# A change to a kernel

A Trainium2 kernel in raw Bass. Each change is traced through the code before it is run; then its result is given, and at the end why.

## The inputs

From the reference program:

~~~python
D_MODEL = 2048
BATCH = 1
SEQ = 256
DEPTH = 1
DEC_BATCH = 8
DEC_SEQ = 1
PAST_LEN = 1024
PAGE_SIZE = 128
H_R = 4
DK_R = 256
DV_R = 256
W_R = H_R * DV_R
CHUNK = 128
ROPE_BASE = 10000.0
GN_EPS = 1e-6
H_F = 8
D_F = 128
W_F = H_F * D_F
Q_BLOCK = 128
D_FF = -(-8 * D_MODEL // (3 * 256)) * 256
D_PLE = 256
LN_EPS = 1e-5
ALPHA = (2.0 * DEPTH) ** 0.25
BETA = (8.0 * DEPTH) ** -0.25
IN_SIZES = (H_R * DK_R, H_R * DK_R, H_R * DV_R, H_R * DV_R, W_F, W_F, W_F, H_F, D_MODEL, D_MODEL)
N_IN = sum(IN_SIZES)
kernel_name = 'hybrid_retention_fox_decoder_step'
~~~

The reference program's inputs, by name, type and shape:

~~~text
x_prompt: float32 [1, 256, 2048]
x_sample: float32 [8, 1, 2048]
state_ret: float32 [1, 8, 4, 256, 256]
cache_k: float32 [1, 80, 128, 8, 128]
cache_v: float32 [1, 80, 128, 8, 128]
cache_logf: float32 [1, 80, 128, 8]
page_table: int32 [8, 8]
p_prompt: float32 [1, 1, 256, 256]
p_sample: float32 [1, 8, 1, 256]
ln_emb_g: float32 [2048]
ln_emb_b: float32 [2048]
w_in: float32 [1, 2048, 11272]
b_f: float32 [1, 8]
gn_g: float32 [1, 4, 256]
w_ret_proj: float32 [1, 1024, 2048]
w_fox_proj: float32 [1, 1024, 2048]
w_out: float32 [1, 2048, 2048]
ln1_g: float32 [1, 2048]
ln1_b: float32 [1, 2048]
w1: float32 [1, 2048, 5632]
w3: float32 [1, 2048, 5632]
w2: float32 [1, 5632, 2048]
w_pg: float32 [1, 2048, 2048]
w_pe: float32 [1, 256, 2048]
ln2_g: float32 [1, 2048]
ln2_b: float32 [1, 2048]
~~~

## The kernel

This version passes the check below. Parts that the changes do not touch are left out, as marked.

~~~python
from contextlib import ExitStack
import numpy as np
import concourse.bass as bass
from concourse import mybir
F32 = mybir.dt.float32
F32R = mybir.dt.float32r
I32 = mybir.dt.int32
ALU = mybir.AluOpType
ACT = mybir.ActivationFunctionType
AX = mybir.AxisListType
ds = bass.ds
P = 128
RING = 4
AHEAD = 3
PAGES = 4
# ... lines 16 to 27 left out
VALUE_AT = (27, 31, 35, 39)
# ... lines 29 to 31 left out
def due(c, at):
    return STARTS.index(c - at) if c - at in STARTS else None
# ... lines 34 to 36 left out
def shape_constants(SEQ, DEC, PAST, H_R):
# ... lines 38 to 52 left out
    parts = {
        "ident": np.eye(P), "eps": np.tile([[1e-5, 1e-6]], (P, 1)), "le": le, "ones": ones, "gt": gt,
# ... lines 55 to 58 left out
    at, where = 0, {}
# ... lines 60 to 64 left out
    def __init__(self, src, rhs, kt0, n_kt, acc, first, last, ready=None):
        self.src, self.rhs, self.kt0, self.n_kt = src, rhs, kt0, n_kt
        self.acc, self.first, self.last, self.ready = acc, first, last, ready
class Phase:
# ... lines 69 to 72 left out
        self.per = [sum(c.first for c in chunks if c.acc == a) for a in (0, 1)]
# ... lines 74 to 76 left out
    def number(self, it, j):
        return it * len(self.chunks) + (self.chunk0 + j)
    def group(self, it, j):
        acc = self.chunks[j].acc
        before = sum(c.first for c in self.chunks[:j + 1] if c.acc == acc) - 1
# ... lines 82 to 84 left out
class Chain:
    def __init__(self, eng, sem):
        self.eng, self.sem, self.base, self.n = eng, sem, 0, 0
    def step(self, ins):
        self.n += 1
        ins.then_inc(self.sem, 1)
        self.eng.wait_ge(self.sem, self.base + self.n)
    def enter(self, it, per):
        self.start, self.per = self.base + self.n, per
# ... lines 94 to 99 left out
def layer_kernel(nc, a, where, gammas, dims):
    D, SEQ, DEC, NPG, NPOOL, H_R, H_F, D_FF = (dims[k] for k in ("D", "SEQ", "DEC", "NPG", "NPOOL", "H_R", "H_F", "D_FF"))
    T = SEQ + DEC
    DT = D // P
# ... lines 104 to 109 left out
    with ctx:
# ... lines 111 to 114 left out
        made = {}
        def place(name, shape, dt, at=None):
            size = int(np.prod(shape[1:])) * 4
            if at is None:
                at, top[0] = top[0], (top[0] + size + 31) // 32 * 32
            assert at % 32 == 0 and at + size <= slab_bytes, (name, at, size)
            made[name] = (at, size)
            return nc.alloc_sbuf_tensor_at(name, shape, dt, offset=base + at)
        def after(name):
            return (made[name][0] + made[name][1] + 31) // 32 * 32
# ... lines 125 to 129 left out
        orT_hi = place("orT_hi", [P, 8, T], F32R)
# ... lines 131 to 138 left out
        page = place("page", [P, PAGES, 1024], F32)
# ... lines 140 to 147 left out
        stateT = place("stateT", [P, H_R, 2, 256], F32, at=(made["cst"][0] + where["mask"][0] * 4 + 31) // 32 * 32)
# ... lines 149 to 151 left out
        pT_hi = place("pT_hi", [P, 2, T], F32R)
# ... lines 153 to 177 left out
        ptab = place("ptab", [1, DEC * NPG], I32)
        ptabP = place("ptabP", [DEC * NPG, 1], I32)
        stat = place("stat", [P, 64], F32)
        small = place("small", [P, 4, 64], F32)
        softs = place("softs", [P, 24], F32)
        def const(name, rows=P):
            at, n = where[name]
            return cst[0:rows, at:at + n]
        ident = const("ident")
# ... lines 187 to 219 left out
        assert after("vr8") <= made["page"][0]
        mix_hi = place("mix_hi", [P, DT, T], F32R, at=made["stateS"][0])
        mix_lo = place("mix_lo", [P, DT, T], F32R, at=after("mix_hi"))
        usum = place("usum", [P, 2, T], F32, at=after("mix_lo"))
        assert after("usum") <= made["cst"][0]
        uT = place("uT", [P, DT, T], F32, at=region)
        side = place("side", [P, DT, T], F32, at=after("uT"))
        assert after("side") <= made["stateS"][0]
        x1_hi = place("x1_hi", [P, DT, T], F32R, at=made["orT_hi"][0])
        x1_lo = place("x1_lo", [P, DT, T], F32R, at=after("x1_hi"))
        assert after("x1_lo") <= region
        scr = made["hT_hi"][0]
        lnsq = place("lnsq", [P, 2, 4, T], F32, at=scr)
        rstd = place("rstd", [P, T], F32, at=after("lnsq"))
        sgt = place("sgt", [P, 2, T], F32, at=after("rstd"))
        gact = place("gact", [P, 2, T], F32, at=after("sgt"))
        stF = place("stF", [P, 2, 2, 2, 256], F32, at=after("gact"))
        vbc = place("vbc", [P, H_R, 256], F32, at=after("stF"))
# ... lines 238 to 249 stand in the diff
        acc = [ctx.enter_context(nc.psum_tensor(f"acc{i}", [P, 2, 512], F32)) for i in range(2)]
        X = ctx.enter_context(nc.psum_tensor("X", [P, 4, 512], F32))
        q_rows = nc.dram_tensor("q_rows", [DEC, 1024], F32, kind="Internal").ap()
        v_rows = nc.dram_tensor("v_rows", [DEC, 1024], F32, kind="Internal").ap()
        def sem(name):
            return ctx.enter_context(nc.semaphore(name))
        raw_in = [sem(f"raw_in{i}") for i in range(RING)]
        st_in = [sem(f"st_in{i}") for i in range(2)]
        st_stored = [sem(f"st_stored{i}") for i in range(2)]
        x_in = [sem(f"x_in{i}") for i in range(5)]
        page_in = [sem(f"page_in{i}") for i in range(PAGES)]
        names = """hi_made lo_made multiplied act_step dve_step ident_in cst_in parrows_in wff_in bf_in ptab_in p_in
          cst_par xn_made xn_act_made xn_scale xs_var x_std xT_ps lf_made wff_hi wff_made side_ps h_made h_hi h_lo ln_std lsg_abs lsg_ln logf_made
          p_hi p_made past_in past_made decay_ps f_evac f_q_sb q_stored f_ktok_ps f_ktok_sb f_score_ps f_score_sb f_exp
          f_prob f_probT_ps f_probT_sb f_vtok_ps f_vtok_sb f_o_ps f_o_hi f_o_lo f_store_k f_store_v f_decay lfd_made
          snew_ps snew_made bias_made r_evac r_rope r_kd_ps r_ps1 r_kd_sb r_st_sb r_v_ps r_v_sb r_o_ps r_o_sb r_s_ps
          r_s_sb r_sum_ps r_cen r_sq r_std r_y r_hi r_lo r_store_s r_store_v q_in page_used sc_made
          soft_ps dg_made sm_made ex_made es_made probT_made pv_ps ov_made vb_in st_scaled
# ... lines 268 to 274 stand in the diff
        def piece(w, col, kt0, n_kt):
            def src(it):
                return w[kt0 * P:(kt0 + n_kt) * P, ds(col(it), NC)].rearrange("(t p) n -> p t n", p=P)
# ... lines 278 to 286 left out
        RQ, RK, RV, RG, FQ, FK, FV, FF = (1024 * i for i in range(8))
        GR = FF + H_F
        GF = GR + D
# ... lines 290 to 293 left out
        def heads(order, per, ready=None):
# ... lines 295 to 300 left out
        phKV = Phase(plan, 2, heads([FK, FV], 512))
# ... lines 302 to 329 left out
        def _(sp):
            sp.dma_start(xtok[0:DEC, 2, :], a["x_sample"]).then_inc(x_in[4], 16)
            for t in range(2):
                for half in range(2):
                    cols = slice(half * 1024, half * 1024 + 1024)
                    sp.dma_start(xtok[:, t, cols], a["x_prompt"][t * P:(t + 1) * P, cols]).then_inc(x_in[t * 2 + half], 16)
            sp.wait_ge(x_in[2], 16)
            def load(ph, it, j):
                c, n = ph.chunks[j], ph.number(it, j)
                src = c.src(it)
                sp.wait_ge(S["lo_made"], n + 1)
                sp.sem_inc(S["sp_step"], 1)
                sp.dma_start(raw[:, j % RING, 0:c.n_kt, :], src).then_inc(raw_in[j % RING], 16)
# ... lines 343 to 346 left out
            for j in range(len(phQ.chunks)):
                load(phQ, 0, j)
                if j == RING - 1:
                    sp.dma_start(wff[:, :, :], a["w_in"][:, FF:FF + H_F].rearrange("(t p) n -> p t n", p=P)).then_inc(S["wff_in"], 16)
                    sp.dma_start(ptok[:, 0:2, :], a["p_prompt"].rearrange("(t p) d -> p t d", p=P)).then_inc(S["p_in"], 16)
                    sp.dma_start(ptok[0:DEC, 2, :], a["p_sample"]).then_inc(S["p_in"], 16)
                    sp.dma_start(bf[:, :], a["b_f"].rearrange("(o n) -> o n", o=1).partition_broadcast(P)).then_inc(S["bf_in"], 16)
                    sp.dma_start(cst[:, n_first:n_const], a["shape_constants"][:, n_first:n_const]).then_inc(S["cst_in"], 16)
            for ph in (phKV, phR, phG):
# ... lines 356 to 367 left out
            for j in range(len(phLast.chunks)):
                load(phLast, 0, j)
            for i in range(8):
# ... lines 371 to 378 stand in the diff
            return it * n_body + (c0 + j // RING + 1)
        def split_hi(act, ph, it, j):
            n, s, k = ph.number(it, j), j % RING, ph.n_kt(j)
            act.wait_ge(raw_in[s], slot_uses(ph, it, j) * 16)
            act.wait_ge(S["multiplied"], n + 1)
            nc.scalar.activation(whi[:, s, 0:k, :], raw[:, s, 0:k, :], ACT.Copy).then_inc(S["hi_made"], 1)
        def split_lo(dve, ph, it, j):
            n, s, k = ph.number(it, j), j % RING, ph.n_kt(j)
            dve.wait_ge(S["hi_made"], n + 1)
            nc.vector.tensor_tensor(wlo[:, s, 0:k, :], raw[:, s, 0:k, :], whi[:, s, 0:k, :].bitcast(F32),
                                    ALU.subtract).then_inc(S["lo_made"], 1)
        def group_done(eng, ph, it, j):
            eng.wait_ge(S["multiplied"], ph.number(it, j) + (RING + 1))
        def side_ahead(split, eng, j):
            if j < len(phPE.chunks):
                split(eng, phPE, 0, j)
            else:
                split(eng, phP, 0, j - len(phPE.chunks))
# ... lines 397 to 399 left out
        def _(pe):
            mm, tr = nc.tensor.matmul, nc.tensor.transpose
            pe.wait_ge(S["ident_in"], 16)
            pe.wait_ge(S["parrows_in"], 16 * 7)
            tr(X[:, 0, 0:104], prow[0:104, :], ident[0:104, 0:104]).then_inc(S["cst_par"], 1)
            def h_tiles(k0, k1):
                for k in range(k0, k1):
# ... lines 407 to 416 left out
                    tr(X[:, b, SEQ:T], xtok[0:DEC, 2, k * P:(k + 1) * P], ident[0:DEC, 0:DEC]).then_inc(S["xT_ps"], 1)
# ... lines 418 to 437 left out
            def multiply(ph, it, j):
                c, n, s = ph.chunks[j], ph.number(it, j), j % RING
                xh, xl = c.rhs
                if c.first:
                    pe.wait_ge(free[c.acc], ph.group(it, j) + 1)
# ... lines 443 to 777 left out
            def token_rows(q, t, k0, n_k):
                n, b = (P, P, DEC)[t], (q * 3 + t) % 4
                if q * 3 + t >= 4:
                    pe.wait_ge(S["tok_made"], q * 3 + t - 3)
                for k in range(k0, k0 + n_k):
                    last = tr(X[0:n, b, k * P:(k + 1) * P], uT[:, q * 4 + k, t * P:t * P + n], ident)
                last.then_inc(S["tok_ps"], 1)
# ... lines 785 to 794 left out
            pe.wait_ge(S["u_made"], 9)
            pe.wait_ge(S["tok_made"], 12)
            for t in range(3):
# ... lines 798 to 827 stand in the diff
            link = Chain(act, S["act_step"])
            act.dma_start(cst[:, 0:n_first], a["shape_constants"][:, 0:n_first]).then_inc(S["ident_in"], 16)
            for n, name in enumerate(("ln_emb_g", "ln_emb_b", "ln1_g", "ln1_b", "ln2_g", "ln2_b")):
# ... lines 831 to 833 left out
            eps_ln, eps_gn = const("eps")[:, 0:1], const("eps")[:, 1:2]
            act.wait_ge(x_in[4], 16)
            xs, rest = xtok[0:DEC, 2, :], h32[0:DEC, 0:8, :].rearrange("p k t -> p (k t)")[:, 0:D]
            link.step(A(rest, xs, ACT.Copy, accum_out=stat[0:DEC, 50:51]))
            link.step(A(stat[0:DEC, 51:52], stat[0:DEC, 50:51], ACT.Copy, scale=-1.0 / D))
            link.step(A(rest, xs, ACT.Square, bias=stat[0:DEC, 51:52], accum_out=stat[0:DEC, 52:53]))
            A(stat[0:DEC, 42:43], stat[0:DEC, 52:53], ACT.Sqrt, bias=eps_ln[0:DEC, :], scale=1.0 / D).then_inc(S["xs_var"], 1)
            act.wait_ge(S["ln_std"], 1)
            A(stat[:, 40:41], stat[:, 33:34], ACT.Sqrt, bias=eps_ln).then_inc(S["x_std"], 1)
            act.wait_ge(S["xn_scale"], 1)
            for q in range(4):
                if q == 2:
                    act.wait_ge(S["ln_std"], 2)
                    A(stat[:, 41:42], stat[:, 35:36], ACT.Sqrt, bias=eps_ln).then_inc(S["x_std"], 1)
                A(xtok[:, 0, q * 512:(q + 1) * 512], xtok[:, 0, q * 512:(q + 1) * 512], ACT.Identity, bias=stat[:, 48:49], scale=stat[:, 44:45])\
                    .then_inc(S["xn_act_made"], 1)
            for k in range(DT):
# ... lines 851 to 853 left out
                A(hT_hi[:, k, :], h32[:, k, :], ACT.Copy).then_inc(S["h_hi"], 1)
            act.wait_ge(S["wff_in"], 16)
            A(wff_hi[:, :, :], wff[:, :, :], ACT.Copy).then_inc(S["wff_hi"], 1)
            def side_hi():
                act.wait_ge(S["side_ps"], 2)
                A(pT_hi[:, :, :], X[:, 2:4, 0:T], ACT.Copy).then_inc(S["p_hi"], 1)
            def forget_logs():
                act.wait_ge(S["lsg_abs"], 1)
                link.step(A(stat[:, 0:16], stat[:, 0:16], ACT.Exp, scale=-1.0))
                link.step(A(small[0:8, 3, 0:8], small[0:8, 3, 0:8], ACT.Exp, scale=-1.0))
                A(stat[:, 0:16], stat[:, 0:16], ACT.Ln, bias=1.0)
                A(small[0:8, 3, 0:8], small[0:8, 3, 0:8], ACT.Ln, bias=1.0).then_inc(S["lsg_ln"], 1)
            def fox_values(it):
# ... lines 867 to 869 left out
                A(vtok[:, :, :], X[:, 0:2, :], ACT.Copy).then_inc(S["f_vtok_sb"], 1)
                A(vs8[:, :], X[0:DEC, 2, :], ACT.Copy).then_inc(S["f_vtok_sb"], 1)
            def fox_result(it):
# ... lines 873 to 879 stand in the diff
                    A(scx[:, :, :], scx[:, :, :], ACT.Exp).then_inc(S["ex_made"], 1)
            for j in range(len(phQ.chunks)):
                split_hi(act, phQ, 0, j + AHEAD)
# ... lines 883 to 886 left out
                if phQ.chunks[j].last:
                    group_done(act, phQ, 0, j)
                    i0, ac = j // 4 * 2, phQ.chunks[j].acc
                    A(qT8[:, i0:i0 + 2, :], acc2(ac), ACT.Copy, scale=QS).then_inc(free[ac], 1)
                    act.wait_ge(free[ac], phQ.group(0, j) + 2)
                    A(qS[:, i0:i0 + 2, :], qT8[:, i0:i0 + 2, SEQ:T], ACT.Copy).then_inc(S["f_evac"], 1)
            for it in range(phKV.iters):
                for j in range(len(phKV.chunks)):
                    split_hi(act, phKV, it, j + AHEAD)
                    if phKV.chunks[j].last:
                        dst, src_s, i0 = ((kT4, kS, 0), (kT4, kS, 2), (vT4, vS, 0), (vT4, vS, 2))[j // 4]
                        group_done(act, phKV, it, j)
                        ac = phKV.chunks[j].acc
                        A(dst[:, i0:i0 + 2, :], acc2(ac), ACT.Copy).then_inc(free[ac], 1)
                        act.wait_ge(free[ac], phKV.group(it, j) + 2)
                        A(src_s[:, it * 4 + i0:it * 4 + i0 + 2, :], dst[:, i0:i0 + 2, SEQ:T], ACT.Copy).then_inc(S["f_evac"], 1)
                    if it == 0 and j == 0:
                        act.wait_ge(S["f_ktok_ps"], 1)
                        A(q8[:, :, :], X[0:DEC, 2:4, :], ACT.Copy).then_inc(S["f_q_sb"], 1)
# ... lines 906 to 909 left out
                    if j == 9:
# ... lines 911 to 913 left out
                        A(ktok[:, :, :], X[:, 0:2, :], ACT.Copy).then_inc(S["f_ktok_sb"], 1)
                        A(ks8[:, :], X[0:DEC, 2, :], ACT.Copy).then_inc(S["f_ktok_sb"], 1)
# ... lines 916 to 922 left out
                    if j == 14:
                        act.wait_ge(S["f_probT_ps"], it + 1)
                        A(probT4[:, :, :], X[:, :, 0:3 * P], ACT.Copy).then_inc(S["f_probT_sb"], 1)
                    sample_step(phKV.number(it, j))
            def ret_result(it, i):
                act.wait_ge(S["r_y"], it * 2 + i + 1)
                k = (it * 2 + i) * 2
                A(orT_hi[:, k:k + 2, 0:SEQ], oR[:, i, :, :], ACT.Copy).then_inc(S["r_hi"], 1)
            for it in range(phR.iters):
                for j in range(len(phR.chunks)):
# ... lines 933 to 942 left out
                    if phR.chunks[j].last and j >= 16:
# ... lines 944 to 946 left out
                        if g < 2:
                            A(rv2[:, g, :, :], acc2(ac), ACT.Copy).then_inc(free[ac], 1)
                            act.wait_ge(free[ac], phR.group(it, j) + 2)
                            A(rvS[:, it * 2 + g, :, :], rv2[:, g, :, SEQ:T], ACT.Copy)
                        else:
# ... lines 952 to 955 left out
                            A(sgS[:, it * 2 + g - 2, :, :], sg2[:, g - 2, :, SEQ:T], ACT.Copy).then_inc(S["r_evac"], 1)
# ... lines 957 to 970 left out
                    if j == 24:
# ... lines 972 to 976 left out
                        A(vtok2[:, :, :, :].rearrange("p h t c -> p h (t c)"), X[:, 1:3, :], ACT.Copy).then_inc(S["r_v_sb"], 1)
                        A(vr8[:, :], X[0:DEC, 0, :], ACT.Copy).then_inc(S["r_v_sb"], 1)
                    if j == 25:
# ... lines 980 to 982 left out
                        A(oR[:, :, :, :].rearrange("p h e t -> p h (e t)"), X[:, 1:3, :], ACT.Copy).then_inc(S["r_o_sb"], 1)
# ... lines 984 to 999 left out
            for it in range(phG.iters):
                for j in range(len(phG.chunks)):
# ... lines 1002 to 1012 left out
                    if c == LAST_STATE + 5:
                        act.wait_ge(S["own_ps"], 4)
                        A(small[:, 2, 0:32], X[:, 1, 0:32], ACT.Sqrt, bias=eps_gn, scale=1.0 / 256.0).then_inc(S["t_std"], 1)
                    if c == LAST_STATE + 7:
                        act.wait_ge(S["t_or"], 1)
                        A(orT_hi[:, :, SEQ:T], orS[:, :, :, :].rearrange("p h e b -> p (h e) b"), ACT.Copy).then_inc(S["t_hi"], 1)
            for j in range(len(phYR.chunks)):
                split_hi(act, phYR, 0, j + AHEAD)
                sample_step(phYR.number(0, j))
                if j == 11:
                    act.wait_ge(S["t_of"], 1)
                    A(ofT_hi[:, :, SEQ:T], small[:, 0, :].rearrange("p (h b) -> p h b", h=H_F), ACT.Copy).then_inc(S["t_hi"], 1)
            act.wait_ge(S["st_ps"], DEC + 1)
            with act.Fori(0, phYF.iters) as it:
                for j in range(len(phYF.chunks)):
                    split_hi(act, phYF, it, j + AHEAD)
                    if phYF.chunks[j].last:
                        act.wait_ge(S["mix_made"], it * 2 + (j // 2 + 1))
                        k = it * 4 + j // 2 * 2
                        A(mix_hi[:, ds(k, 2), :], gate[:, ds(k, 2), 0, :], ACT.Copy).then_inc(S["mix_hi_made"], 1)
# ... lines 1033 to 1035 left out
            def square(q):
# ... lines 1037 to 1039 left out
                A(lnsq[:, q % 2, :, :], uT[:, q * 4:q * 4 + 4, :], ACT.Square).then_inc(S["sq_made"], 1)
            def deviation():
                act.wait_ge(S["lnv_ps"], 4)
                A(rstd[:, :], X[:, 1, 0:T], ACT.Sqrt, bias=eps_ln, scale=1.0 / D).then_inc(S["lnstd_made"], 1)
# ... lines 1044 to 1048 left out
            def side_out(j):
                group_done(act, phPE, 0, j)
                ac = phPE.chunks[j].acc
                A(side[:, j * 2:j * 2 + 2, :], acc2(ac), ACT.Copy).then_inc(free[ac], 1)
# ... lines 1053 to 1063 left out
            for q in range(4):
# ... lines 1065 to 1070 left out
                for k in range(q * 4, q * 4 + 4):
# ... lines 1072 to 1075 left out
                    A(x1_hi[:, k, :], uT[:, k, :], ACT.Copy).then_inc(S["x1_hi_made"], 1)
# ... lines 1077 to 1084 left out
            def state_scale(it, half):
                act.wait_ge(st_in[half], it * 16 + (16 * DEC // 2 + 16))
                for i in range(2):
                    st = stF[:, half, i, :, :].rearrange("p d e -> p (d e)")
                    last = A(st, st, ACT.Copy, scale=gammas[half * 2 + i])
                last.then_inc(S["st_scaled"], 1)
            for half, (ups, down) in enumerate(ffn):
                for pair0, up in ups:
                    g0 = pair0 - half * HF2 // 2
                    with act.Fori(0, up.iters) as it:
                        for j in range(len(up.chunks)):
# ... lines 1096 to 1102 left out
                            if j == 7:
                                act.wait_ge(S["g_made"], it + (pair0 + 1))
                                A(g_hi[:, ds(it * 2 + g0 * 2, 2), :], gact[:, :, :], ACT.Copy).then_inc(S["g_hi_made"], 1)
                with act.Fori(0, down.iters) as it:
                    for j in range(len(down.chunks)):
# ... lines 1108 to 1119 stand in the diff
            link = Chain(dve, S["dve_step"])
            for name, n in CREDIT.items():
                dve.sem_inc(S[name], n)
            def stats(t, half):
# ... lines 1124 to 1127 left out
            def norm_scale(t, n):
                link.step(V.reciprocal(stat[0:n, 44 + t:45 + t], stat[0:n, 40 + t:41 + t]))
            def normalise(q):
                cols = slice(q * 512, (q + 1) * 512)
                V.tensor_scalar(xtok[:, 1, cols], xtok[:, 1, cols], stat[:, 34:35], stat[:, 45:46], ALU.subtract, ALU.mult).then_inc(S["xn_made"], 1)
                V.tensor_scalar(xtok[0:DEC, 2, cols], xtok[0:DEC, 2, cols], stat[0:DEC, 51:52], stat[0:DEC, 46:47], ALU.add, ALU.mult)\
                    .then_inc(S["xn_made"], 1)
            def h_rows(k0, k1):
                for k in range(k0, k1):
                    dve.wait_ge(S["xT_ps"], k + 1)
                    V.tensor_scalar(h32[:, k, :], X[:, k % 4, 0:T], par[:, k:k + 1], par[:, 16 + k:17 + k], ALU.mult, ALU.add)\
# ... lines 1139 to 1141 left out
            V.bn_aggr(stat[:, 32:34], small[:, 0, 0:24]).then_inc(S["ln_std"], 1)
# ... lines 1143 to 1148 left out
            V.bn_aggr(stat[:, 34:36], small[:, 1, 0:24]).then_inc(S["ln_std"], 1)
# ... lines 1150 to 1169 left out
            V.tensor_tensor(wff_lo[:, :, :], wff[:, :, :], wff_hi[:, :, :].bitcast(F32), ALU.subtract).then_inc(S["wff_made"], 1)
            def side_lo():
# ... lines 1172 to 1174 left out
                V.tensor_tensor(pT_lo[:, :, :], X[:, 2:4, 0:T], pT_hi[:, :, :].bitcast(F32), ALU.subtract).then_inc(S["p_made"], 1)
# ... lines 1176 to 1188 left out
            def forget_made():
# ... lines 1190 to 1192 left out
                V.tensor_tensor(logf_tok[:, :, :].rearrange("p t h -> p (t h)"), zt, stat[:, 0:16], ALU.subtract).then_inc(S["logf_made"], 1)
                V.tensor_tensor(logfS[:, :], zs, small[0:8, 3, 0:8], ALU.subtract).then_inc(S["logf_made"], 1)
                dve.wait_ge(S["logf_made"], 2)
                dve.wait_ge(S["h_lo"], DT)
            def fox_result(it):
                dve.wait_ge(S["f_o_hi"], it + 1)
                V.tensor_tensor(ofT_lo[:, it * 4:it * 4 + 4, 0:SEQ], X[:, 0:2, :].rearrange("p b (i t) -> p (b i) t", i=2),
                                ofT_hi[:, it * 4:it * 4 + 4, 0:SEQ].bitcast(F32), ALU.subtract).then_inc(S["f_o_lo"], 1)
            def sample_step(c):
                for p, at in enumerate(KEY_AT):
                    m = due(c, at)
                    if m is not None:
# ... lines 1205 to 1208 left out
                        dve.wait_ge(page_in[n % 2], (n // 2 + 1) * 16)
# ... lines 1210 to 1215 left out
                if m is not None:
                    if m == 0:
                        dve.wait_ge(S["bias_made"], 1)
                    dve.wait_ge(S["page_used"], HEADS + (m + 1) * NPG * H_F)
# ... lines 1220 to 1223 left out
                    V.tensor_reduce(mx1[:, :], scx[:, 0:NPG, :].rearrange("s p h -> s h p"), axis=AX.X, op=ALU.max).then_inc(S["sc_made"], 1)
# ... lines 1225 to 1380 left out
            def own_norm():
# ... lines 1382 to 1384 left out
                for e in range(2):
                    ins = V.tensor_tensor(orS[:, :, e, :], orS[:, :, e, :], rec, ALU.mult)
# ... lines 1387 to 1462 left out
            with dve.Fori(0, phO.iters) as it:
                link.enter(it, 8)
                for j in range(len(phO.chunks)):
                    split_lo(dve, phO, it, j + AHEAD)
                    if phO.chunks[j].last:
# ... lines 1468 to 1475 left out
                        ins = V.tensor_tensor(usum[:, :, :], usum[:, :, :], u, ALU.add)
# ... lines 1477 to 1482 left out
            def norm(g0):
# ... lines 1484 to 1487 left out
                for q in range(4):
                    u = uT[:, q * 4:q * 4 + 4, :]
                    V.tensor_tensor(u, u, sgt[:, 0:1, :].broadcast_to([P, 4, T]), ALU.subtract).then_inc(S["cen_made"], 1)
# ... lines 1491 to 1496 left out
                for q in range(4):
                    u = uT[:, q * 4:q * 4 + 4, :]
                    V.tensor_tensor(u, u, rstd[:, :].unsqueeze(1).broadcast_to([P, 4, T]), ALU.mult).then_inc(S["scaled"], 1)
# ... lines 1500 to 1505 left out
                    for k in range(q * 4, q * 4 + 2):
                        dve.wait_ge(S["x1_hi_made"], k + 1)
                        V.tensor_tensor(x1_lo[:, k, :], uT[:, k, :], x1_hi[:, k, :].bitcast(F32), ALU.subtract).then_inc(S["x1_lo_made"], 1)
            norm(32)
            with dve.Fori(0, phP.iters) as it:
                link.enter(it, 8)
                for j in range(len(phP.chunks)):
                    split_lo(dve, phP, it, j + AHEAD)
                    if phP.chunks[j].last:
# ... lines 1515 to 1518 left out
                        V.scalar_tensor_tensor(out=u, in0=u, scalar=ALPHA, in1=sgt[:, :, :], op0=ALU.mult, op1=ALU.add).then_inc(S["r_res"], 1)
                link.leave(phP.iters)
            def down_step(ph, it, j, last_half):
# ... lines 1522 to 1524 left out
                V.tensor_tensor(u, u, acc2(n), ALU.add).then_inc(free[n], 1)
# ... lines 1526 to 1539 left out
            for half, (ups, down) in enumerate(ffn):
                for pair0, up in ups:
                    g0 = pair0 - half * HF2 // 2
                    with dve.Fori(0, up.iters) as it:
                        link.enter(it, 1)
                        for j in range(len(up.chunks)):
# ... lines 1546 to 1548 left out
                            if j == 7:
# ... lines 1550 to 1556 left out
                                V.tensor_tensor(g_lo[:, ds(it * 2 + g0 * 2, 2), :], gact[:, :, :], g_hi[:, ds(it * 2 + g0 * 2, 2), :].bitcast(F32), ALU.subtract)\
# ... lines 1558 to 1564 left out
            def block_stats(q, t, k0):
                n, b = (P, P, DEC)[t], (q * 3 + t) % 4
                i = q * 2 + k0 // 2
                return V.bn_stats(small[0:n, t, i * 6:i * 6 + 6], X[0:n, b, k0 * P:(k0 + 2) * P])
# ... lines 1569 to 1575 stand in the diff
                block_stats(q, t, 0)
                if q < 3:
                    block_stats(q, t, 2)
                gained(q, t, 0, 4 if q < 3 else 2)
            for j in range(len(phLast.chunks)):
# ... lines 1581 to 1591 stand in the diff
                if j in (2, 4, 6):
                    token_step(j // 2 - 1, 2)
                if j == 9:
                    for t in range(3):
                        token_step(3, t)
                if phLast.chunks[j].last:
                    n = phLast.chunks[j].acc
                    group_done(dve, phLast, 0, j)
                    u = uT[:, 12 + n * 2:14 + n * 2, :]
                    V.tensor_tensor(u, u, acc2(n), ALU.add).then_inc(free[n], 1)
                    dve.wait_ge(free[n], phLast.group(0, j) + 2)
                    dve.sem_inc(S["u_made"], 1)
            for t in range(3):
                dve.wait_ge(S["tok_ps"], 13 + t)
                ins = block_stats(3, t, 2)
            link.step(ins)
            for t, n in enumerate((P, P, DEC)):
                ins = V.bn_aggr(moments[0:n, t, :], small[0:n, t, 0:48])
            ins.then_inc(S["ln_std"], 1)
            for t in range(3):
                gained(3, t, 2, 2)
# ... lines 1613 to 1630 stand in the diff
            pool.dma_start(ptab[:, :], a["page_table"]).then_inc(S["ptab_in"], 16)
            pool.wait_ge(S["ptab_in"], 32)
            pool.indirect_dma_start(out=Lp[:, :], out_offset=None, in_=a["cache_logf"].rearrange("n s h -> n (s h)"),
                                    in_offset=bass.IndirectOffsetOnAxis(ap=ptabP[:, :], axis=0)).then_inc(S["past_in"], 16)
            for k in range(DT):
                pool.wait_ge(S["h_hi"], k + 1)
                nc.gpsimd.tensor_tensor(hT_lo[:, k, :], h32[:, k, :], hT_hi[:, k, :].bitcast(F32), ALU.subtract).then_inc(S["h_lo"], 1)
            pool.wait_ge(S["ptab_in"], 32)
# ... lines 1639 to 1641 left out
            def store_keys(it):
                cols = slice(it * 512, it * 512 + 512)
                pool.wait_ge(S["f_ktok_sb"], it * 2 + 2)
                pool.dma_start(a["fox_k_prompt"].rearrange("(t p) c -> p t c", p=P)[:, :, cols], ktok[:, :, :]).then_inc(S["f_store_k"], 16)
                pool.dma_start(a["fox_k_sample"][:, cols], ks8[:, :]).then_inc(S["f_store_k"], 16)
            def store_values(it):
                cols = slice(it * 512, it * 512 + 512)
                pool.wait_ge(S["f_vtok_sb"], it * 2 + 2)
                pool.dma_start(a["fox_v_prompt"].rearrange("(t p) c -> p t c", p=P)[:, :, cols], vtok[:, :, :]).then_inc(S["f_store_v"], 16)
                pool.dma_start(a["fox_v_sample"][:, cols], vs8[:, :]).then_inc(S["f_store_v"], 16)
            def load_key(n):
                if n >= 2:
# ... lines 1654 to 1664 stand in the diff
                pool.dma_start(qbc[:, :], q_rows[m:m + 1, :].partition_broadcast(P)).then_inc(S["q_in"], 16)
            def load_state(k):
                if k >= 2:
# ... lines 1668 to 1670 left out
            def load_half(k, half):
                if k:
                    pool.wait_ge(st_stored[half], k * 16)
                pool.dma_start(stF[:, half, :, :, :].rearrange("p h d e -> p (h d) e"),
                               a["state_ret"][k:k + 1, half * 2:half * 2 + 2].rearrange("o h (d p) e -> p (o h d) e", p=P)).then_inc(st_in[half], 16)
            def load_state_value(k):
                if k:
                    pool.wait_ge(S["st_new"], 2 * k)
                pool.dma_start(vbc[:, :, :].rearrange("p h e -> p (h e)"), v_rows[k:k + 1, :].partition_broadcast(P)).then_inc(S["vb_in"], 16)
            def store_half(k, half):
                pool.wait_ge(S["st_new"], 2 * k + half + 1)
                pool.dma_start(a["ret_state_sample"][k:k + 1, half * 2:half * 2 + 2].rearrange("o h (d p) e -> p (o h d) e", p=P),
                               stF[:, half, :, :, :].rearrange("p h d e -> p (h d) e")).then_inc(st_stored[half], 16)
# ... lines 1684 to 1696 left out
            for c in range(FIRST, phYF.chunk0):
                for p, at in enumerate(KEY_AT):
                    m = due(c, at)
                    if m is not None and m * NPG + p + 2 < DEC * NPG:
# ... lines 1701 to 1711 stand in the diff
                    if c == phKV.number(it + 1, 2):
                        store_values(it)
                    if c == phR.number(it, 25):
# ... lines 1715 to 1724 stand in the diff
                    pool.wait_ge(S["r_lo"], 4)
                    load_state(0)
                    pool.wait_ge(S["multiplied"], phG.chunk0 + RING + 1)
                    load_state(1)
                k = state_due(c, 1)
                if k is not None and k + 2 < DEC:
                    load_state(k + 2)
            for q in range(4):
                for k in range(q * 4 + 2, q * 4 + 4):
                    pool.wait_ge(S["x1_hi_made"], k + 1)
                    nc.gpsimd.tensor_tensor(x1_lo[:, k, :], uT[:, k, :], x1_hi[:, k, :].bitcast(F32), ALU.subtract).then_inc(S["x1_lo_pool"], 1)
# ... lines 1736 to 1739 left out
            for k in range(DEC):
# ... lines 1741 to 1743 left out
                store_half(k, 1)
                if k + 1 < DEC:
                    load_state_value(k + 1)
# ... lines 1747 to 1754 stand in the diff
            pool.wait_ge(S["r_store_v"], 32)
            pool.wait_ge(S["lf_stored"], 32)
            pool.wait_ge(st_stored[0], 16 * DEC)
            pool.wait_ge(st_stored[1], 16 * DEC)
SLAB_BASE = 16512
def kernel(**inputs):
# ... lines 1761 to 1763 left out
    _, SEQ, D = x["x_prompt"].shape
    DEC, NPG = x["page_table"].shape
    NPOOL, PAGE = x["cache_k"].shape[1:3]
    H_F, D_F = x["cache_k"].shape[3:]
    _, _, H_R, DK, DV = x["state_ret"].shape
    dims = {"D": D, "SEQ": SEQ, "DEC": DEC, "NPG": NPG, "NPOOL": NPOOL, "H_R": H_R, "H_F": H_F, "D_FF": x["w1"].shape[2]}
    blob, where, gammas = shape_constants(SEQ, DEC, NPG * PAGE, H_R)
    shaped = {
        "x_prompt": (SEQ, D), "x_sample": (DEC, D), "state_ret": (DEC, H_R, DK, DV),
# ... lines 1773 to 1799 left out
~~~

## The check

Each version is built for the chip and then run in the instruction-level simulator with its race detector on. The run must end, and the outputs must be finite and agree with the reference within bounds. A version can fail by a data race, a semaphore race, a deadlock, NaN or inf, wrong values, a read of memory that it has not written, or a refusal by the build. The simulator fills memory that was never written with NaN and refuses most reads of bytes that still belong to an earlier tile.

## Change 1, to the kernel above

~~~diff
--- before.py
+++ after.py
@@ -238,12 +238,17 @@
         assert after("vbc") <= made["orT_hi"][0]
         ug = place("ug", [P, 2, D], F32, at=made["x1_hi"][0])
         gB = place("gB", [P, D], F32, at=after("ug"))
-        lift = place("lift", [34, D], F32, at=after("gB"))
-        assert after("lift") <= after("x1_lo")
-        yS = place("yS", [DEC, D], F32, at=made["lnsq"][0])
-        shift = place("shift", [34, T], F32, at=made["rstd"][0])
+        tokS = place("tokS", [DEC, D], F32, at=after("gB"))
+        assert after("tokS") <= after("x1_lo")
+        rows = place("rows", [5, D], F32R, at=made["lnsq"][0])
+        bg = place("bg", [2, D], F32, at=made["stF"][0])
+        bg_hi = place("bg_hi", [2, D], F32R, at=made["vbc"][0])
+        assert after("rows") <= made["rstd"][0] and after("bg_hi") <= made["orT_hi"][0]
+        bg_lo = place("bg_lo", [2, D], F32R, at=made["stateT"][0])
+        shift = place("shift", [5, T], F32R, at=made["rstd"][0])
         moments, tail_rstd, tail_std = stat[:, 0:6].rearrange("p (t v) -> p t v", t=3), stat[:, 8:11], stat[:, 12:15]
-        offset = stat[:, 16:22].rearrange("p (t v) -> p t v", t=3)
+        tail_off = stat[:, 24:27]
+        offset = pT_hi[:, 0, 0:15].rearrange("p (t v) -> p t v", t=3)
         g_hi = place("g_hi", [P, HF2, T], F32R, at=after("uT"))
         g_lo = place("g_lo", [P, HF2, T], F32R, at=after("g_hi"))
         assert after("g_lo") <= made["usum"][0]
@@ -268,7 +273,7 @@
           st_new st_ps qd_made oe_made own_ps orS_made lf_stored t_of t_cen t_sq
           t_std t_or t_hi t_lo mix_made mix_hi_made mix_lo_made u_made lnm_ps cen_made sq_made
           lnv_ps lnstd_made x1_made x1_hi_made x1_lo_made x1_lo_pool r_res g_made g_hi_made g_lo_made scaled x1_act_made
-          tok_ps tok_made rows_in off_made shift_ps y_tok y8_tok y_stored acc0_free acc1_free sp_step""".split()
+          tok_ps tok_made rows_in bg_hi_made bg_lo_made off_made y_tok y8_tok y_stored acc0_free acc1_free sp_step""".split()
         S = {n: sem(n) for n in names}
         free = [S["acc0_free"], S["acc1_free"]]
         W = {k: a[k] for k in ("w_in", "w_ret_proj", "w_fox_proj", "w_out", "w1", "w3", "w2", "w_pg", "w_pe")}
@@ -371,8 +376,8 @@
                 t, cols = i % 2, slice(i // 2 * 512, i // 2 * 512 + 512)
                 sp.wait_ge(S["y_tok"], i + 1)
                 sp.dma_start(a["y_prompt"][t * P:(t + 1) * P, cols], ug[:, t, cols]).then_inc(S["y_stored"], 16)
-            sp.wait_ge(S["y8_tok"], 4)
-            sp.dma_start(a["y_sample"], yS[:, :]).then_inc(S["y_stored"], 16)
+            sp.wait_ge(S["y8_tok"], 1)
+            sp.dma_start(a["y_sample"], tokS[:, :]).then_inc(S["y_stored"], 16)
             sp.wait_ge(S["y_stored"], 16 * 9)
         def slot_uses(ph, it, j):
             n_body, c0 = len(ph.chunks) // RING, ph.chunk0 // RING
@@ -798,30 +803,23 @@
                 token_rows(3, t, 2, 2)
             pe.wait_ge(S["off_made"], 1)
             for t, n in enumerate((P, P, DEC)):
-                last = mm(X[32:34, 0, t * P:t * P + n], offset[0:n, t, :], ident[0:n, 0:n], start=True, stop=True)
+                last = mm(X[0:5, 0, t * P:t * P + n], offset[0:n, t, :].bitcast(F32), ident[0:n, 0:n], start=True, stop=True)
             last.then_inc(S["tok_ps"], 1)
+            pe.wait_ge(S["rows_in"], 128)
             pe.wait_ge(S["off_made"], 2)
             pe.wait_ge(S["tok_made"], 15)
-            def shift_prompt(i, out):
-                t, q = i % 2, i // 2
-                mm(out, shift[32:34, t * P:(t + 1) * P], lift[32:34, q * 512:(q + 1) * 512], start=True, stop=True).then_inc(S["shift_ps"], 1)
-            def scale_sample(q, out):
-                mm(out, shift[0:34, SEQ:T], lift[0:34, q * 512:(q + 1) * 512], start=True, stop=True).then_inc(S["shift_ps"], 1)
-            shift_prompt(0, acc[0][:, 0, :])
-            shift_prompt(1, acc[0][:, 1, :])
-            shift_prompt(2, acc[1][:, 0, :])
-            scale_sample(0, X[0:DEC, 0, :])
-            shift_prompt(3, acc[1][:, 1, :])
-            scale_sample(1, X[0:DEC, 1, :])
-            shift_prompt(4, X[:, 2, :])
-            shift_prompt(5, X[:, 3, :])
-            pe.wait_ge(S["y_tok"], 1)
-            shift_prompt(6, acc[0][:, 0, :])
-            pe.wait_ge(S["y_tok"], 2)
-            shift_prompt(7, acc[0][:, 1, :])
-            for q in (2, 3):
-                pe.wait_ge(S["y8_tok"], q - 1)
-                scale_sample(q, X[0:DEC, q - 2, :])
+            def shifted(t, q, out):
+                n = (P, P, DEC)[t]
+                mm(out, shift[:, t * P:t * P + n], rows[:, q * 512:(q + 1) * 512], start=True, stop=True).then_inc(S["tok_ps"], 1)
+            shifted(0, 0, acc[0][:, 0, :])
+            shifted(1, 0, acc[0][:, 1, :])
+            shifted(0, 1, acc[1][:, 0, :])
+            shifted(1, 1, acc[1][:, 1, :])
+            for q in range(4):
+                shifted(2, q, X[0:DEC, q, :])
+            for i in range(4, 8):
+                pe.wait_ge(S["y_tok"], i - 3)
+                shifted(i % 2, i // 2, acc[i // 2 % 2][:, i % 2, :])
         @block.scalar
         def _(act):
             A = nc.scalar.activation
@@ -873,7 +871,22 @@
                 act.wait_ge(S["f_o_ps"], it + 1)
                 A(ofT_hi[:, it * 4:it * 4 + 4, 0:SEQ], X[:, 0:2, :].rearrange("p b (i t) -> p (b i) t", i=2), ACT.Copy)\
                     .then_inc(S["f_o_hi"], 1)
+            def load_value(n):
+                if n >= 2:
+                    act.wait_ge(S["pv_ps"], n)
+                number = act.value_load(ptab[0:1, n:n + 1], min_val=0, max_val=NPOOL - 1)
+                act.dma_start(page[:, 2 + n % 2, :], a["cache_v"][ds(number, 1)].rearrange("o s c -> s (o c)")).then_inc(page_in[2 + n % 2], 16)
             def sample_step(c):
+                for i, at in enumerate(VALUE_AT):
+                    m = due(c, at + 1)
+                    if m is not None and m * NPG + 2 * i + 2 < DEC * NPG:
+                        load_value(m * NPG + 2 * i + 2)
+                        load_value(m * NPG + 2 * i + 3)
+                if c == phKV.number(1, 5):
+                    act.wait_ge(S["ptab_in"], 32)
+                    act.wait_ge(S["decay_ps"], 1)
+                    load_value(0)
+                    load_value(1)
                 m = due(c, EXP_AT)
                 if m is not None:
                     act.wait_ge(S["sm_made"], m + 1)
@@ -1108,12 +1121,11 @@
                         split_hi(act, down, it, j + AHEAD)
             for j in range(AHEAD, len(phLast.chunks)):
                 split_hi(act, phLast, 0, j)
-            A(stat[:, 24:25], eps_ln, ACT.Sqrt)
+            act.wait_ge(S["rows_in"], 48)
+            A(bg_hi[:, :], bg[:, :], ACT.Copy).then_inc(S["bg_hi_made"], 1)
+            A(stat[:, 28:29], eps_ln, ACT.Sqrt)
             act.wait_ge(S["ln_std"], 3)
             A(tail_std, moments[:, :, 1], ACT.Sqrt, bias=eps_ln).then_inc(S["x_std"], 1)
-            for q, n in enumerate((4, 6, 11, 12)):
-                act.wait_ge(S["shift_ps"], n)
-                A(yS[:, q * 512:(q + 1) * 512], X[0:DEC, q % 2, :], ACT.Copy).then_inc(S["y8_tok"], 1)
         @block.vector
         def _(dve):
             V = nc.vector
@@ -1569,7 +1581,7 @@
             def gained(q, t, k0, n_k):
                 n, b = (P, P, DEC)[t], (q * 3 + t) % 4
                 cols = slice((q * 4 + k0) * P, (q * 4 + k0 + n_k) * P)
-                out = ug[:, t, cols] if t < 2 else lift[0:DEC, cols]
+                out = ug[:, t, cols] if t < 2 else tokS[:, cols]
                 V.tensor_tensor(out, X[0:n, b, k0 * P:(k0 + n_k) * P], gB[0:n, cols], ALU.mult).then_inc(S["tok_made"], 1)
             def token_step(q, t):
                 dve.wait_ge(S["tok_ps"], q * 3 + t + 1)
@@ -1581,11 +1593,13 @@
                 if j + AHEAD < len(phLast.chunks):
                     split_lo(dve, phLast, 0, j + AHEAD)
                 if j == 0:
-                    V.memset(lift[0:32, :], 0.0)
-                    V.memset(shift[0:32, :], 0.0)
-                    V.memset(moments, 0.0)
-                    link.step(V.memset(offset, 1.0))
+                    link.step(V.memset(moments, 0.0))
+                    link.step(V.memset(tail_off, 1.0))
+                    link.step(V.tensor_copy(offset[:, :, 0:2], tail_off.unsqueeze(2).broadcast_to([P, 3, 2])))
                     dve.wait_ge(S["rows_in"], 48)
+                if j == 8:
+                    dve.wait_ge(S["bg_hi_made"], 1)
+                    V.tensor_tensor(bg_lo[:, :], bg[:, :], bg_hi[:, :].bitcast(F32), ALU.subtract).then_inc(S["bg_lo_made"], 1)
                 if j in (1, 3, 5):
                     token_step(j // 2, 0)
                     token_step(j // 2, 1)
@@ -1613,18 +1627,23 @@
             dve.wait_ge(S["x_std"], 3)
             dve.wait_ge(S["ln_std"], 3)
             link.step(V.reciprocal(tail_rstd, tail_std))
-            V.tensor_scalar(shift[0:DEC, SEQ:T], ident[0:DEC, 0:DEC], tail_rstd[0:DEC, 2:3], None, ALU.mult)
-            V.scalar_tensor_tensor(out=offset[:, :, 1], in0=moments[:, :, 0], scalar=-1.0, in1=tail_rstd, op0=ALU.mult, op1=ALU.mult)\
-                .then_inc(S["off_made"], 1)
+            link.step(V.scalar_tensor_tensor(out=tail_off, in0=moments[:, :, 0], scalar=-1.0, in1=tail_rstd, op0=ALU.mult, op1=ALU.mult))
+            link.step(V.tensor_copy(offset[:, :, 2:4], tail_off.unsqueeze(2).broadcast_to([P, 3, 2])))
+            V.tensor_tensor(offset[:, :, 4], tail_off, offset[:, :, 2].bitcast(F32), ALU.subtract).then_inc(S["off_made"], 1)
             dve.wait_ge(S["tok_ps"], 16)
-            V.tensor_copy(shift[32:34, :], X[32:34, 0, 0:T]).then_inc(S["off_made"], 1)
+            V.tensor_copy(shift[:, :], X[0:5, 0, 0:T]).then_inc(S["off_made"], 1)
             dve.wait_ge(S["tok_made"], 15)
-            for i, n in enumerate((1, 2, 3, 5, 7, 8, 9, 10)):
+            def finished(i):
                 t, cols = i % 2, slice(i // 2 * 512, i // 2 * 512 + 512)
-                out = (acc[0][:, 0, :], acc[0][:, 1, :], acc[1][:, 0, :], acc[1][:, 1, :], X[:, 2, :], X[:, 3, :], acc[0][:, 0, :], acc[0][:, 1, :])[i]
-                dve.wait_ge(S["shift_ps"], n)
-                V.scalar_tensor_tensor(out=ug[:, t, cols], in0=ug[:, t, cols], scalar=tail_rstd[:, t:t + 1], in1=out, op0=ALU.mult, op1=ALU.add)\
-                    .then_inc(S["y_tok"], 1)
+                dve.wait_ge(S["tok_ps"], 17 + i + (4 if i >= 4 else 0))
+                V.scalar_tensor_tensor(out=ug[:, t, cols], in0=ug[:, t, cols], scalar=tail_rstd[:, t:t + 1], in1=acc[i // 2 % 2][:, i % 2, :],
+                                       op0=ALU.mult, op1=ALU.add).then_inc(S["y_tok"], 1)
+            for i in range(6):
+                finished(i)
+            V.scalar_tensor_tensor(out=tokS[:, :], in0=tokS[:, :], scalar=tail_rstd[0:DEC, 2:3], in1=X[0:DEC, :, :].rearrange("p b c -> p (b c)"),
+                                   op0=ALU.mult, op1=ALU.add).then_inc(S["y8_tok"], 1)
+            for i in range(6, 8):
+                finished(i)
         @block.gpsimd
         def _(pool):
             pool.dma_start(ptabP[:, :], a["page_table"].rearrange("o n -> n o")).then_inc(S["ptab_in"], 16)
@@ -1654,11 +1673,6 @@
                     pool.wait_ge(S["page_used"], HEADS + (n - 1) * H_F)
                 number = pool.value_load(ptab[0:1, n:n + 1], min_val=0, max_val=NPOOL - 1)
                 pool.dma_start(page[:, n % 2, :], a["cache_k"][ds(number, 1)].rearrange("o s c -> s (o c)")).then_inc(page_in[n % 2], 16)
-            def load_value(n):
-                if n >= 2:
-                    pool.wait_ge(S["pv_ps"], n)
-                number = pool.value_load(ptab[0:1, n:n + 1], min_val=0, max_val=NPOOL - 1)
-                pool.dma_start(page[:, 2 + n % 2, :], a["cache_v"][ds(number, 1)].rearrange("o s c -> s (o c)")).then_inc(page_in[2 + n % 2], 16)
             def load_query(m):
                 if m:
                     pool.wait_ge(S["page_used"], HEADS + m * NPG * H_F)
@@ -1701,11 +1715,6 @@
                         load_key(m * NPG + p + 2)
                     if p == NPG - 1 and m is not None and m + 1 < DEC:
                         load_query(m + 1)
-                for i, at in enumerate(VALUE_AT):
-                    m = due(c, at)
-                    if m is not None and m * NPG + 2 * i + 2 < DEC * NPG:
-                        load_value(m * NPG + 2 * i + 2)
-                        load_value(m * NPG + 2 * i + 3)
                 for it in range(2):
                     if c == phKV.number(it, 10):
                         store_keys(it)
@@ -1715,10 +1724,6 @@
                         store_ret_values(it)
                     if c == phR.number(it, 27):
                         store_ret_state(it)
-                if c == phKV.number(1, 5):
-                    pool.wait_ge(S["decay_ps"], 1)
-                    load_value(0)
-                    load_value(1)
                 if c == phG.chunk0:
                     pool.wait_ge(S["r_store_v"], 32)
                     pool.wait_ge(S["r_store_s"], 32)
@@ -1747,8 +1752,12 @@
                     load_half(k + 1, 1)
             pool.wait_ge(S["multiplied"], ffn[1][1].chunk0 + RING)
             pool.dma_start(gB[:, :], a["ln2_g"].rearrange("(o n) -> o n", o=1).partition_broadcast(P)).then_inc(S["rows_in"], 16)
-            pool.dma_start(lift[32:33, :], a["ln2_b"].rearrange("(o n) -> o n", o=1)).then_inc(S["rows_in"], 16)
-            pool.dma_start(lift[33:34, :], a["ln2_g"].rearrange("(o n) -> o n", o=1)).then_inc(S["rows_in"], 16)
+            for n, name in enumerate(("ln2_b", "ln2_g")):
+                pool.dma_start(bg[n:n + 1, :], a[name].rearrange("(o n) -> o n", o=1)).then_inc(S["rows_in"], 16)
+            pool.wait_ge(S["bg_hi_made"], 1)
+            pool.wait_ge(S["bg_lo_made"], 1)
+            for n, (part, r) in enumerate(((bg_hi, 0), (bg_lo, 0), (bg_hi, 1), (bg_lo, 1), (bg_hi, 1))):
+                pool.dma_start(rows[n:n + 1, :], part[r:r + 1, :]).then_inc(S["rows_in"], 16)
             pool.wait_ge(S["f_store_k"], 64)
             pool.wait_ge(S["f_store_v"], 64)
             pool.wait_ge(S["r_store_s"], 32)
~~~

### Trace

1. Hunks in order.
- Placement: `tokS` replaces `lift`. `rows` sits at `lnsq`, `bg` at `stF`, `bg_hi` at `vbc`, `bg_lo` at `stateT` and `shift` [5,T] at `rstd`. `tail_off` is stat 24:27, and `offset` lies in `pT_hi`.
- Semaphores: `bg_hi_made` and `bg_lo_made` are added and `shift_ps` is dropped.
- Sync: one `y8_tok` wait, and `tokS` is stored.
- PE: a 5-row offset transpose, then float32r `shifted` into acc0, acc1 and X banks 0-3.
- Scalar: `load_value` arrives with `page_in[2..3]`, `bg_hi` is written, the warm-up Sqrt moves to stat 28, and the `yS` copies go.
- Vector: new memsets, `bg_lo`, the split offset and `finished`.
- Pool: `load_value` goes, two loads fill `bg`, and five copies fill `rows`.

2. Sizes, with T = 264. `lnsq` takes 2*4*264*4 = 8448 bytes and `rows` 8192, so it ends before `rstd`. `shift` takes 1056 bytes, the size of `rstd`. `stF` takes 2*2*2*256*4 = 8192 bytes per partition, and `bg` 2048*4 = 8192, so `bg` covers both halves of `stF` on partitions 0 and 1. `bg_hi` takes 8192 bytes from `vbc` (4096), ending 30112 bytes past `hT_hi`. The assert against `orT_hi` bounds it; two [P,16,T] tensors there would span 33792. `tokS` has the size of the old `lift`.

3. Do the five rows give the right sum? Offset columns 0 and 1 are 1.0, columns 2 and 3 the rounded offset, column 4 the remainder. The rows are b_hi, b_lo, g_hi, g_lo, g_hi. The product is b + off_hi*g_hi + off_hi*g_lo + off_lo*g_hi. Only the lo*lo term is missing, and it is tiny. The three transposes share X bank 0 with `start=True`. Each clears bits and not data, and they use disjoint columns, so nothing is lost.

4. Are the offset bytes written before use? `moments` is zeroed in full, which covers sample rows 8 to 127. `tail_off` is memset under `link.step` and then copied to columns 0:2. Columns 2:4 are stepped, and column 4 carries `off_made`. PE waits for `off_made` 1. The Sqrt at stat 28 does not touch 24:27. `pT_hi` last serves the side projections, which precede `phLast`.

5. `rows_in` counts. The first three DMAs give 48, which Scalar and Vector await. The next five are issued only after `bg_hi_made` and `bg_lo_made`, both of which follow 48. No later increment can meet the wait for 48. PE waits for 128 = 8*16, so the full total is required.

6. Can `bg_hi_made` at j == 8 deadlock Vector? HF2 is 22 tiles, so 12 chunks are likely, though the list is left out. At j = 8 Vector has already split chunk 11, which needed `hi_made` for it. Scalar is then past its last split and waits only for `rows_in` 48, which Pool supplies without Vector. No cycle appears.

7. PE and Vector at the tail. `tok_ps` is 16 after the offset. acc0 and acc1 give 17 to 20, the samples 21 to 24, and i = 4..7 give 25 to 28. `finished(i)` waits for 17..20 and then 25..28, which matches. i = 4 overwrites acc0 bank 0 after `y_tok` 1, and i = 7 overwrites acc1 bank 1 after `y_tok` 4. The sample read of X comes after `finished(5)`, at 26, so all four sample products are complete. X bank 0 is reused only after `off_made` 2. `y_tok` reaches 8, `y8_tok` 1, and the stores total nine.

8. `load_value` on Scalar. `act.wait_ge(S["pv_ps"], n)` now blocks the engine that also splits chunks. For i = 0, load 2 waits for 2 and load 3 for 3. If `pv_ps` starts with a credit of one, two finished pages satisfy both. Without a credit, load 3 would wait for page 2 and Scalar could stall the pipeline. The CREDIT table and PE's increments are left out. `act.wait_ge(S["st_ps"], DEC + 1)` hints at such credits, but the question stays open and carries no verdict. `ptab` is covered by `ptab_in` 32.

9. What orders the `bg` loads after earlier users of `stF`? The previous owner is the state stream. `store_half(k, half)` issues a DMA reading `stF[:, half]` and increments `st_stored[half]` by 16 on completion. Reuse inside the stream is guarded by `pool.wait_ge(st_stored[half], k * 16)`, at most 7*16 = 112, for load 7. The store for k = 7 brings each semaphore to 128.

10. After the loop, Pool runs `pool.wait_ge(S["multiplied"], ffn[1][1].chunk0 + RING)`, issues the `gB` load, then the two loads into `bg`. The waits for 128, `pool.wait_ge(st_stored[0], 16 * DEC)` and the one for half 1, stand at the very end, after all `bg` and `rows` DMAs. `multiplied` counts PE chunks. PE need not know whether a store DMA has finished, and no printed line on another engine waits for `st_stored`. Lines 1741 to 1743 are hidden inside the loop, ahead of `store_half(k, 1)`. A wait there could not cover the half-1 store of k = 7, which is issued after them.

11. Does sharing the Pool queue order the two? The Trainium skill, in "DMA: Bandwidth & Descriptors", says that nothing orders DMAs across the 16 engines and that the ordering available is the completion semaphore. The store is a 128-partition transfer, while `bg[n:n+1, :]` covers one partition and can be split differently, so store reads of partition 0 or 1 and the new writes can fall on different engines. The store of k = 7 half 1 reads bytes 4096 to 8191 of `stF`, and `bg` writes the same bytes on partitions 0 and 1. This is an unordered read and write.

12. Was it there before? `lift` lay in the `x1` region and `yS` in `lnsq`, neither touching `stF`. The overlap is new. `bg_hi` over `vbc` is different: its readers ended before `st_new` 16, which Pool awaited in `store_half(7, 1)` before issuing `bg`, and Scalar follows `rows_in`.

13. Weighing. The arithmetic, the counts and the tail order hold. The `pv_ps` question rests on unseen lines. The `bg` load over the last `stF` stores has no completion wait on the printed lines, and the closing waits come too late. In time the stores may well be finished, but a race detector needs an order, not luck. The forecast is a data race in SBUF between the last state stores and the loads of `ln2_b` and `ln2_g`.

Verdict before the run: it fails with a data race (chance of passing: 22 in 100).

### Result

The version failed with a data race.

~~~text
RaceCondition: Single-core race (core 0)
WRITE(bg_152) without proper synchronization with prior op READ(stF_146) that updates st_stored0 to 128, but this WRITE only waited on st_stored0 >= 112. Both are SDMA packets (numbered per (queue, engine) ring, over the whole run, in the order their producers registered them): prior is packets on SWDGE queue 0 (qPoolDynamic) engines 0,1,2,3,4,5,6,7,8,9,10,11,12,13,14,15 (#136 on engine 0); current is packets on SWDGE queue 0 (qPoolDynamic) engines 0,1,2,3,4,5,6,7,8,9,10,11,12,13,14,15 (#139 on engine 0): the two DMAs spray these bytes over their engines differently (or the simulator does not  [cut]
Prior Instruction I-17287 :  PL DMACopy wait:S[st_new]>=15 out=[dt.float32@out_ret_state_sample_set+1835008:[[256, 128], [32768, 4], [1, 256]]] in=[dt.float32@stF_146_set:[[2048, 128], [256, 4], [1, 256]]] queue=qPoolDynamic mode=Copy oob_is_err=True cce_op=AluOpType.bypass single_packet=False ant_dge_precooked=False  update:S[st_stored0]+=16
Current Instruction I-17292 :  PL DMACopy out=[dt.float32@bg_152_set:[[2048, 1], [128, 16], [1, 128]]] in=[dt.float32@in_ln2_b_set:[[128, 16], [1, 1], [1, 128]]] queue=qPoolDynamic mode=Copy oob_is_err=True cce_op=AluOpType.bypass single_packet=False ant_dge_precooked=False  update:S[rows_in]+=16
~~~

## Trying a fix

Steps 9 to 11 found it. The prior READ(stF_146) is `store_half(7, 0)`, taking `st_stored0` to 128; WRITE(bg_152) is the `ln2_b` load, ordered only by 112. Both halves need the full count before `bg`, since `bg` covers both. The message's closing text is cut.

~~~diff
--- before.py
+++ after.py
@@ -1753,4 +1753,6 @@
             pool.wait_ge(S["multiplied"], ffn[1][1].chunk0 + RING)
             pool.dma_start(gB[:, :], a["ln2_g"].rearrange("(o n) -> o n", o=1).partition_broadcast(P)).then_inc(S["rows_in"], 16)
+            pool.wait_ge(st_stored[0], 16 * DEC)
+            pool.wait_ge(st_stored[1], 16 * DEC)
             for n, name in enumerate(("ln2_b", "ln2_g")):
                 pool.dma_start(bg[n:n + 1, :], a[name].rearrange("(o n) -> o n", o=1)).then_inc(S["rows_in"], 16)
~~~

Each half is stored eight times, so 16 * 8 = 128 is reachable, and Pool has issued every store before the new waits. They put both last reads of `stF` before `bg` is written and depend on no later engine, so no cycle arises. No space or other count changes. The remaining risk is a hidden second race at a reused place, such as `bg_lo` over `stateT` or `offset` in `pT_hi`, whose earlier users are partly left out. Chance of passing: 84 in 100.

The patched version passed the check.

The run confirms that the two waits for 128 before the `bg` loads close the race, and that the reused places named as a risk bring no second failure in the check; the patched version was not run on a chip. The patch cures the fault and keeps the whole change. It gives up any possible overlap of the `bg` loads with the last state stores. The two closing waits for 128 are now redundant.

## Why change 1 failed

The rule that decides is on the page "DMA: Bandwidth & Descriptors" of the Trainium skill: sharing a queue does not order two DMAs across the engines, and the completion semaphore does. Before the change these lines needed no such wait, because nothing was placed over `stF` after its last store. A chip has the same hole: a late store would write `ln2_b` values into `ret_state_sample`. Whether a store is ever that late was not run.

The trace in hindsight. The forecast was right, and steps 9 to 11 reached the real cause. Step 11 works the overlap out for half 1, while the message reports half 0; step 9 had put both semaphores at 128, and the repair waits on both.

Step 8 left the `pv_ps` credit open. The patched version keeps the same Scalar `load_value` and passes, so that doubt closes for the check. Step 6 leaned on a guessed chunk count and step 12 on left-out readers of `vbc`; the patched version passes with both places unchanged. Step 10 left open whether lines hidden in the loop cover the half-0 store; the message settles that, since the write had waited only for 112.

To carry over. When a tail buffer is placed over a streamed DMA buffer, check that the new write is ordered after the completion count of the last store out of it, by its own wait or by one ordered before it. Here the stream's reuse waits stop one store short, and a count of PE chunks says nothing of the store. A shared Pool queue orders a later write after an earlier read only where both packets are in one ring, so it does not replace that wait when the two DMAs put the same bytes on different engines.
